# A change to a kernel

A Trainium2 kernel in Tile for eight cores. Each change is traced through the code before it is run; then its result is given, and at the end why.

## The inputs

From the reference program:

~~~python
D_MODEL = 2048
BATCH = 1
SEQ = 256
DEPTH = 1
D_MIX = D_MODEL
HEAD_DIM = 128
ATT_HEADS = (D_MIX // 2) // HEAD_DIM
D_ATT = ATT_HEADS * HEAD_DIM
D_RNN = D_MIX - D_ATT
RNN_BLOCKS = 8
RNN_BLOCK = D_RNN // RNN_BLOCKS
CONV_WIDTH = 4
LRU_C = 8.0
Q_BLOCK = 128
COL_Q = 0
COL_K = COL_Q + D_ATT
COL_V = COL_K + D_ATT
COL_F = COL_V + D_ATT
COL_RX = COL_F + ATT_HEADS
COL_RG = COL_RX + D_RNN
D_IN_PROJ = COL_RG + D_RNN
N_GROUPS = 4
EXPERTS_PER_GROUP = 8
N_EXPERTS = N_GROUPS * EXPERTS_PER_GROUP
TOP_K_INNER = 2
D_EXPERT = D_MODEL // 8
D_PLE = 256
FORGET_BIAS_INIT = 2.0
EPS = 1e-6
kernel_name = "hymba_fox_rglru_hmoe_layer"
~~~

The reference program's inputs, by name, type and shape, before any split over the cores:

~~~text
x: bfloat16 [1, 256, 2048]
p: bfloat16 [1, 1, 256, 256]
mix_norm: bfloat16 [1, 2048]
w_in: bfloat16 [1, 2048, 5128]
b_forget: bfloat16 [1, 8]
q_norm: bfloat16 [1, 128]
k_norm: bfloat16 [1, 128]
conv_w: bfloat16 [1, 4, 1024]
conv_b: bfloat16 [1, 1024]
w_rec_gate: bfloat16 [1, 8, 128, 128]
b_rec_gate: bfloat16 [1, 1024]
w_in_gate: bfloat16 [1, 8, 128, 128]
b_in_gate: bfloat16 [1, 1024]
lru_lambda: bfloat16 [1, 1024]
w_out: bfloat16 [1, 2048, 2048]
ffn_norm: bfloat16 [1, 2048]
w_router_group: bfloat16 [1, 2048, 4]
w_router_expert: bfloat16 [1, 2048, 32]
w_expert_gate: bfloat16 [1, 32, 2048, 256]
w_expert_up: bfloat16 [1, 32, 2048, 256]
w_expert_down: bfloat16 [1, 32, 256, 2048]
ple_norm: bfloat16 [1, 2048]
w_ple_gate: bfloat16 [1, 2048, 2048]
w_ple_up: bfloat16 [1, 256, 2048]
~~~

## The kernel

This version passes the check below. Parts that the changes do not touch are left out, as marked.

~~~python
import numpy as np
import concourse.bass as bass
from concourse import mybir
from concourse.replica_groups import get_cc_xor_peer_info, get_hbm_peer
RG = [list(range(8))]
BF = mybir.dt.bfloat16
FH = mybir.dt.float16
F32 = mybir.dt.float32
U32 = mybir.dt.uint32
I32 = mybir.dt.int32
AF = mybir.ActivationFunctionType
OP = mybir.AluOpType
AX = mybir.AxisListType
C8 = ("core_a", "core_b", "hbm")
SL = ("hbm", "core_a", "core_b")
EPS = 1e-6
MIX_SCALE = 1.0 / 64.0
CAP = 64
RW = 37
DEPTH = 4
LNEXP = "natural_log_exp_and_others"
EXPS = "exp_and_others"
# ... lines 23 to 42 left out
def col_slice(r):
    return (r % 2) * 4 + r // 2
def swap_with_pair(tc, nc, cc, dst, src, sem):
    for arm in tc.SwitchCoreId([mybir.EngineType.Pool], n=128):
        peer = get_hbm_peer(arm.pa)
        cc.remote_dma(dst, src, remote_sem=sem, pid=peer.peer_pid, routing_id=peer.peer_routing_id,
                      dma_engine_mask=peer.peer_dma_mask)
    cc.wait_inc(sem, 16, acquire=[dst])
def kernel(tc, ins, outs):
    nc = tc.nc
    ins = {k: v[tuple(slice(None) for _ in v.shape)] for k, v in ins.items()}
    out = outs[0]
    V, S, G, T = nc.vector, nc.scalar, nc.gpsimd, nc.tensor
    sync_dep = mybir.DependencyInfo(mybir.DependencyClass.Sync, mybir.DependencyReason.DATA)
    pid = nc.sync.partition_id()
    pidV = nc.vector.partition_id()
    pidG = nc.gpsimd.partition_id()
    with tc.sbuf_pool(name="w", bufs=1) as wp, tc.sbuf_pool(name="s", bufs=1) as sp, \
            tc.psum_pool(name="ps", bufs=1) as pp, \
            tc.manual_schedule():
        def ps(tag, shape, dt=F32, name=None):
            return pp.tile(shape, dt, tag=tag, name=name or ("ps_" + tag))
        def st(shape, dt=F32, name=None, tag=None):
            return sp.tile(shape, dt, name=name, tag=tag or name)
        mrall = wp.tile([128, 8, 256], FH, name="mrall")
        maall = wp.tile([128, 8, 256], FH, name="maall")
        rtall = wp.tile([128, 8, 2 * RW], F32, name="rtall")
        hall = [wp.tile([128, 8, 256], BF, name="hall%d" % t) for t in range(2)]
        yall = [wp.tile([128, 8, 256], BF, name="yall%d" % t) for t in range(2)]
        pall = [wp.tile([128, 8, 256], BF, name="pall%d" % t) for t in range(2)]
        pss = st([128, 8, 2], F32, "pss")
        rcs = st([128, 2], F32, "rcs")
        rcr = st([128, 2, 256], F32, "rcr")
        rcq = [st([128, 392], F32, "rcq%d" % t) for t in range(2)]
        bufs = [mrall, maall, rtall, pss, rcs, rcr] + hall + yall + pall + rcq
        with tc.collective(replica_groups=RG, shared_outs=[b[:] for b in bufs], sems=len(bufs) + 2) as cc:
            semi = iter(cc.sems)
            def gather(dst, src):
                s_ = next(semi)
                n = cc.remote_dma_broadcast_einops(dst, src, remote_sem=s_, repeat="R p f -> S p R f")
                return cc.wait_inc(s_, n, acquire=[dst])
            big = []
            def wload(o, i, after=None):
                d = nc.sync.dma_start(out=o, in_=i)
                if len(big) >= DEPTH:
                    tc.add_manual_dep(d.ins, big[-DEPTH].ins.name, sync_dep, reason="throttle")
                if after is not None:
                    tc.add_manual_dep(d.ins, after.ins.name, sync_dep, reason="exchange first")
                big.append(d)
                return d
# ... lines 93 to 97 left out
            e0 = wp.tile([128, 4096], BF, name="e0", tag="A0")
            x_sb = e0[:, 0:2048].rearrange("p (t c) -> p t c", t=2)
            e0f = e0[:, 2048:4096].bitcast(F32)
            e2 = wp.tile([128, 2048], F32, name="e2", tag="A2")
# ... lines 102 to 108 left out
            W2 = wp.tile([128, 8, 512], BF, name="W2", tag="A3")
            W1 = wp.tile([128, 8, 776], BF, name="W1", tag="A4")
            wo = wp.tile([128, 16, 256], BF, name="wo", tag="A5")
# ... lines 112 to 136 left out
            def sload(n):
                for _ in range(n):
                    o_i = next(small, None)
                    if o_i is not None:
                        ld(out=o_i[0], in_=o_i[1])
# ... lines 142 to 161 left out
            wgu = [wp.tile([128, 16, 512], BF, name="wgu%d" % g) for g in range(4)]
# ... lines 163 to 168 left out
            def stream(n, after=None):
                for _ in range(n):
                    if chunks:
                        wload(*chunks.pop(0), after=after)
                        after = None
            stream(8)
            def warm(bank, n, cols=256):
                w_ps = ps(bank, [128, cols], F32, "w_ps")
                for _ in range(n):
                    T.matmul(w_ps[:], identh[:], ntri[:, 0:cols], start=True, stop=True)
# ... lines 179 to 215 left out
            L = st([128, 2, 4 + RW], F32, "L")
            G.memset(L[:, :, 0:4], -1e30)
            xc = wp.tile([128, 2, 256], BF, name="xc")
# ... lines 219 to 224 left out
            wi_ps = ps("b4", [128, 128], F32, "wi_ps")
# ... lines 226 to 229 left out
            xhl = wp.tile([128, 2, 8, 256], FH, name="xhl", tag="A1")
# ... lines 231 to 234 left out
            sqb = wp.tile([128, 2, 1024], BF, name="sqb", tag="A6")
            sqj = st([128, 256], BF, "sqj")
            sqk = st([128, 128], BF, "sqk")
            rx_ps = ps("b4", [128, 2, 256], F32, "rx_ps")
            rg_ps = ps("b5", [128, 2, 256], F32, "rg_ps")
            tpx = {}
            def tp(j):
                tpx[j] = ps(("b0", "b1", "b6", "b7", "b2", "b3")[j % 6], [128, 256], BF, "tpx")
                for t in range(2):
                    T.transpose(tpx[j][:, t * 128:(t + 1) * 128], x_sb[:, t, j * 128:(j + 1) * 128], identb[:])
                S.activation(xh[:, j, :], tpx[j][:], AF.Copy, scale=gmix[:, j:j + 1])
            def tpl(j):
                V.scalar_tensor_tensor(out=xl[:, j, :], in0=tpx[j][:], scalar=gmix[:, j:j + 1], in1=xh[:, j, :],
                                       op0=OP.mult, op1=OP.subtract)
# ... lines 249 to 273 left out
            def mm2(hd, k):
                T.matmul(rx_ps[:, hd, :], W2[:, k, hd * 128:hd * 128 + 128], xh[:, k, :], start=(k == 0), stop=(k == 7))
                T.matmul(rg_ps[:, hd, :], W2[:, k, 256 + hd * 128:384 + hd * 128], xh[:, k, :], start=(k == 0), stop=(k == 7))
            for k in range(8):
                mm2(0, k)
            pv2_ps = ps("b2", [128, 32], BF, "pv2_ps")
            rb_ps = ps("b7", [128, 256], F32, "rb_ps")
            for k in range(8):
                mm2(1, k)
            for t in range(2):
                T.matmul(rb_ps[:, t * 128:(t + 1) * 128], onesf[:], dg[t][:], start=True, stop=True)
            rrow = e0f[:, 0:256]
            S.copy(rrow[:], rb_ps[:])
            snr = e2[:, 0:512].rearrange("p (a b) -> p a b", a=2)
            V.tensor_tensor(out=snr[:, 0, :].unsqueeze(1), in0=rx_ps[:, bass.ds(othV, 1), :], in1=rrow[:].unsqueeze(1), op=OP.mult)
            V.tensor_tensor(out=snr[:, 1, :].unsqueeze(1), in0=rg_ps[:, bass.ds(othV, 1), :], in1=rrow[:].unsqueeze(1), op=OP.mult)
            swap_with_pair(tc, nc, cc, rcr[:], snr[:], next(semi))
            rxs = e2[:, 1296:1555]
            gs = e2[:, 1556:1812]
            V.memset(rxs[:, 0:3], 0.0)
            V.tensor_tensor(out=rxs[:, 3:259].unsqueeze(1), in0=rx_ps[:, bass.ds(ownV, 1), :], in1=rrow[:].unsqueeze(1), op=OP.mult)
            V.tensor_tensor(out=gs[:].unsqueeze(1), in0=rg_ps[:, bass.ds(ownV, 1), :], in1=rrow[:].unsqueeze(1), op=OP.mult)
            T.transpose(pv2_ps[:], par2[:], identb[0:32, 0:32])
            pv = st([128, 32], F32, "pv")
# ... lines 298 to 316 left out
            def mm1(t, k):
                ts = slice(t * 128, (t + 1) * 128)
                T.matmul(qk_p[t][:], xh[:, k, ts], W1[:, k, 0:512], start=(k == 0), stop=False)
                T.matmul(vf_p[t][:], xh[:, k, ts], W1[:, k, 512:776], start=(k == 0), stop=False)
                T.matmul(qk_p[t][:], xl[:, k, ts], W1[:, k, 0:512], start=False, stop=(k == 7))
                T.matmul(vf_p[t][:, 256:264], xl[:, k, ts], W1[:, k, 768:776], start=False, stop=(k == 7))
            def qkview(ap, w):
                return ap.rearrange("p (j h c) -> p j h c", j=2, c=128)[:, :, bass.ds(w, 1), :]
            sent = {}
            def send_qkv(t):
                S.activation(snq[t][:, 0:256].rearrange("p (j h c) -> p j h c", j=2, h=1), qkview(qk_p[t][:], othS), AF.Copy, scale=rstd[:, t:t + 1])
                V.tensor_scalar(out=snq[t][:, 256:384], in0=vf_p[t][:, bass.ds(othV * 128, 128)], scalar1=rstd[:, t:t + 1], scalar2=None, op0=OP.mult)
                sent[t] = V.tensor_scalar(out=snq[t][:, 384:392], in0=vf_p[t][:, 256:264], scalar1=rstd[:, t:t + 1], scalar2=None, op0=OP.mult)
                return swap_with_pair(tc, nc, cc, rcq[t][:], snq[t][:], next(semi))
# ... lines 331 to 342 left out
            gt_ps = ps("b6", [128, 2, 256], F32, "gt_ps")
# ... lines 344 to 364 left out
            S.activation(s2[:], s2[:], AF.Ln, bias=tiny[:])
            S.activation(s2[:], s2[:], AF.Exp, scale=0.5)
            V.scalar_tensor_tensor(out=g3[:], in0=g3[:], scalar=1.0, in1=gsc[:], op0=OP.add, op1=OP.mult)
            iy = st([128, 256], F32, "iy", "T5")
# ... lines 369 to 371 left out
            z = st([128, 2], F32, "z")
            zt = st([128, 2], F32, "zt")
            lf = st([128, 2], F32, "lf")
            lfh = st([128, 2, 2, 128], FH, "lfh", "U2")
            ms = st([128, 4], F32, "ms")
            msr = st([128, 4], F32, "msr")
            vt = st([128, 2, 128], FH, "vt")
            qs = [st([128, 2, 128], F32, "qs%d" % t) for t in range(2)]
            qn = [st([128, 2, 128], F32, "qn%d" % t) for t in range(2)]
            kT = st([128, 256], F32, "kT", "U3")
            qT = st([128, 256], F32, "qT", "U4")
            PT = st([128, 3, 128], FH, "PT")
            ma = st([128, 256], FH, "ma")
            bfp = bfg[:, bass.ds(pidV, 1)]
            def recv_qkv(t):
# ... lines 387 to 390 left out
                V.scalar_tensor_tensor(out=sqk[:], in0=qs[t][:, 1, :], scalar=1.0, in1=qs[t][:, 1, :], op0=OP.mult, op1=OP.mult,
                                       accum_out=ms[:, 2 * t + 1:2 * t + 2])
                S.activation(sqj[:, 0:128], qs[t][:, 0, :], AF.Square, accum_out=ms[:, 2 * t:2 * t + 1])
                V.tensor_tensor(out=z[:, t:t + 1], in0=z[:, t:t + 1], in1=bfp, op=OP.add)
                S.activation(msr[:, 2 * t:2 * t + 2], ms[:, 2 * t:2 * t + 2], AF.Ln, scale=1.0 / 128, bias=epst[:])
                S.activation(zt[:, t:t + 1], z[:, t:t + 1], AF.Abs)
                S.activation(msr[:, 2 * t:2 * t + 2], msr[:, 2 * t:2 * t + 2], AF.Exp, scale=-0.5)
                S.activation(zt[:, t:t + 1], zt[:, t:t + 1], AF.Exp, scale=-1.0)
                V.scalar_tensor_tensor(out=vt[:, t, :], in0=vf_p[t][:, bass.ds(ownV * 128, 128)], scalar=rstd[:, t:t + 1],
                                       in1=rcq[t][:, 256:384], op0=OP.mult, op1=OP.add)
            def norm_qk(t):
                V.tensor_scalar(out=qn[t][:, 1, :], in0=qs[t][:, 1, :], scalar1=msr[:, 2 * t + 1:2 * t + 2], scalar2=None, op0=OP.mult)
                S.activation(qn[t][:, 0, :], qs[t][:, 0, :], AF.Copy, scale=msr[:, 2 * t:2 * t + 1])
                S.activation(zt[:, t:t + 1], zt[:, t:t + 1], AF.Ln, bias=1.0)
                tq = ps(("b7", "b5")[t], [128, 2, 128], F32, "tq%d" % t)
                for j in (1, 0):
                    T.transpose(tq[:, j, :], qn[t][:, j, :], identf[:])
                V.scalar_tensor_tensor(out=lf[:, t:t + 1], in0=z[:, t:t + 1], scalar=0.0, in1=zt[:, t:t + 1], op0=OP.min, op1=OP.subtract)
                V.tensor_scalar(out=lfh[:, t, 0, :], in0=onesf[:], scalar1=lf[:, t:t + 1], scalar2=None, op0=OP.mult)
                S.copy(kT[:, t * 128:(t + 1) * 128], tq[:, 1, :])
                V.tensor_scalar(out=qT[:, t * 128:(t + 1) * 128], in0=tq[:, 0, :], scalar1=qkg[:], scalar2=None, op0=OP.mult)
                V.scalar_tensor_tensor(out=lfh[:, t, 1, :], in0=onesf[:], scalar=lf[:, t:t + 1], in1=lfh[:, t, 0, :], op0=OP.mult, op1=OP.subtract)
            def logits(b):
                kk = 128 * (b + 1)
                lg = ps("b%d" % b, [128, kk], F32, "lg%d" % b)
                for i in range(2):
                    T.matmul(lg[:], lfh[:, 0, i, :], ntri[:, 0:kk], start=(i == 0), stop=False)
                T.matmul(lg[:, b * 128:kk], identb[:], maskb[:], start=False, stop=False)
                if b == 1:
                    for i in range(2):
                        T.matmul(lg[:, 128:256], lfh[:, 1, i, :], ntri[:, 0:128], start=False, stop=False)
                T.matmul(lg[:], qT[:, b * 128:(b + 1) * 128], kT[:, 0:kk], start=False, stop=True)
                return lg
            nm = [st([128, 1], F32, "nm%d" % b) for b in range(2)]
            rs = [st([128, 1], F32, "rs%d" % b) for b in range(2)]
            ri = [st([128, 1], F32, "ri%d" % b) for b in range(2)]
            pr = [st([128, 128 * (b + 1)], F32, "pr%d" % b) for b in range(2)]
            ph = [st([128, 128 * (b + 1)], FH, "ph%d" % b) for b in range(2)]
            def soft_max(b, lg):
                V.tensor_reduce(out=nm[b][:], in_=lg[:], axis=AX.X, op=OP.max, negate=True)
                S.activation(pr[b][:], lg[:], AF.Exp, bias=nm[b][:], accum_out=rs[b][:])
            def soft_div(b):
                V.reciprocal(ri[b][:], rs[b][:])
                V.tensor_scalar(out=ph[b][:], in0=pr[b][:], scalar1=ri[b][:], scalar2=None, op0=OP.mult)
                return ph[b]
            def attend(b, ph):
                pt_ps = ps("b6", [128, b + 1, 128], FH, "pt_ps%d" % b)
                for j in range(b + 1):
                    T.transpose(pt_ps[:, j, :], ph[:, j * 128:(j + 1) * 128], identh[:])
                S.copy(PT[:, b, :], pt_ps[:, 0, :])
                if b == 1:
                    V.tensor_copy(PT[:, 2, :], pt_ps[:, 1, :])
                at_ps = ps("b7", [128, 128], F32, "at_ps%d" % b)
                T.matmul(at_ps[:], vt[:, 0, :], PT[:, b, :], start=True, stop=(b == 0))
                if b == 1:
                    T.matmul(at_ps[:], vt[:, 1, :], PT[:, 2, :], start=False, stop=True)
                return V.tensor_scalar(out=ma[:, b * 128:(b + 1) * 128], in0=at_ps[:], scalar1=MIX_SCALE, scalar2=None, op0=OP.mult)
# ... lines 448 to 460 left out
            recv_qkv(1)
            soft_max(0, lg0)
            px_ps = ps("b4", [128, 528], BF, "px_ps")
            T.transpose(px_ps[:, 512:528], par3[:], identb[0:16, 0:16])
            for j in range(2):
                for t in range(2):
                    T.transpose(px_ps[:, j * 256 + t * 128:j * 256 + (t + 1) * 128], xc[:, t, j * 128:(j + 1) * 128], identb[:])
            warm("b6", 6)
            norm_qk(1)
            xcT = st([128, 2, 256], BF, "xcT")
            S.copy(xcT[:].rearrange("p a b -> p (a b)"), px_ps[:, 0:512])
            ph0 = soft_div(0)
            lg1 = logits(1)
            hoT = [ps("b%d" % (2 + j), [128, 256], F32, "hoT%d" % j) for j in range(2)]
            def out_rnn(rr):
                for r in rr:
                    for j in range(2):
                        T.matmul(hoT[j][:], wo[:, 8 + r, j * 128:(j + 1) * 128], mrall[:, r, :], start=(r == 0), stop=False)
            pt_ps = ps("b6", [128, 2, 128], FH, "pt_ps")
            T.transpose(pt_ps[:, 0, :], ph0[:], identh[:])
            soft_max(1, lg1)
            V.tensor_copy(PT[:, 0, :], pt_ps[:, 0, :])
            out_rnn(range(1))
            at0_ps = ps("b7", [128, 128], F32, "at0_ps")
            T.matmul(at0_ps[:], vt[:, 0, :], PT[:, 0, :], start=True, stop=True)
            V.tensor_scalar(out=ma[:, 0:128], in0=at0_ps[:], scalar1=MIX_SCALE, scalar2=None, op0=OP.mult)
            pv3 = st([128, 16], F32, "pv3")
            S.copy(pv3[:], px_ps[:, 512:528])
            ph1 = soft_div(1)
            out_rnn(range(1, 4))
            pt1_ps = ps("b6", [128, 2, 128], FH, "pt1_ps")
# ... lines 492 to 496 left out
            at1_ps = ps("b7", [128, 128], F32, "at1_ps")
# ... lines 498 to 512 left out
            def router(j, t):
                T.matmul(rl_ps[t][:, 0:36], hT[:, j, t * 128:(t + 1) * 128], wrf[:, j, :], start=(j == 0), stop=(j == 1))
# ... lines 515 to 523 left out
            for t in range(2):
                for j in range(2):
                    T.matmul(rl_ps[t][:, 36:37], hsq[:, j, t * 128:(t + 1) * 128], onesb[:, 0:1], start=(j == 0), stop=(j == 1))
            S.copy(rt[:, 0, :], rl_ps[0][:])
            rt_ready = V.tensor_copy(rt[:, 1, :], rl_ps[1][:])
            gather(rtall[:], rt[:].rearrange("p a b -> p (a b)"))
            for t in range(2):
                for j in range(2):
                    T.transpose(h1_ps[t][:, j * 128:(j + 1) * 128], hT[:, j, t * 128:(t + 1) * 128], identf[:])
                V.tensor_tensor(out=h1b[:, t, :], in0=h1_ps[t][:], in1=gff[:], op=OP.mult)
                gather(hall[t][:], h1b[:, t, :])
            warm("b7", 4)
            warm("b7", 26)
            stream(99, rt_ready)
            for g in range(4):
                a = wp.tile([128, 2, 2048], BF, name="wd%d" % g, tag="A%d" % g)
                wd.append(a)
            for pr_ in range(2):
                for ch in range(4):
                    cs = slice(ch * 512, ch * 512 + 512)
                    for g in (2 * pr_, 2 * pr_ + 1):
                        wload(wd[g][:, :, cs], wed[:, bass.ds(pid + 8 * g, 1), :, cs].rearrange("p e k d -> p (e k) d"))
            wpg = wp.tile([128, 16, 256], BF, name="wpg", tag="A4")
            def tail_loads():
                ld(out=p_sb[:], in_=ins["p"][0, 0].rearrange("(t p) c -> p t c", p=128))
                ld(out=wpu[:], in_=ins["w_ple_up"][0].rearrange("(k p) c -> p k c", p=128))
                for kg in range(4):
                    ks = slice(kg * 4, kg * 4 + 4)
                    wload(wpg[:, ks, :], ins["w_ple_gate"][0].rearrange("(k p) c -> p k c", p=128)[:, ks, :], after=y_ready[1] if kg == 1 else None)
            V.tensor_reduce(out=L[:, :, 4:], in_=rtall[:].rearrange("p r (t f) -> p t f r", t=2), axis=AX.X, op=OP.add)
            r1 = st([128, 2, 1], F32, "r1")
# ... lines 555 to 562 left out
            O = st([128, 2, 2, 32], F32, "O", "T8")
# ... lines 564 to 588 left out
            for _ in range(2):
                b_.append(lambda: V.tensor_tensor(out=r1t[:], in0=r1[:], in1=r1[:], op=OP.mult))
                b_.append(lambda: V.scalar_tensor_tensor(out=r1t[:], in0=r1t[:], scalar=-0.5, in1=r1x[:], op0=OP.mult, op1=OP.mult))
                b_.append(lambda: V.scalar_tensor_tensor(out=r1[:], in0=r1t[:], scalar=1.5, in1=r1[:], op0=OP.add, op1=OP.mult))
            b_.append(lambda: V.tensor_tensor(out=ge[:], in0=L[:, :, 4:8], in1=gmx[:, :, 0:1].to_broadcast([128, 2, 4]), op=OP.subtract))
            while a_ or b_:
                if a_:
                    a_.pop(0)()
                if b_:
                    b_.pop(0)()
            pos_ps = ps("b6", [128, 2, 32], F32, "pos_ps")
            T.matmul(pos_ps[:, 0, :], stri[:], sel[:, 0], start=True, stop=True)
            T.matmul(pos_ps[:, 1, :], onesb[:], sel[:, 0], start=True, stop=False)
            T.matmul(pos_ps[:, 1, :], stri[:], sel[:, 1], start=False, stop=True)
            gsum = st([128, 2], F32, "gsum")
            e21 = st([128, 2], F32, "e21")
            V.tensor_tensor(out=e21[:].unsqueeze(2), in0=mx[:, :, 1:2], in1=mx[:, :, 0:1], op=OP.subtract)
            for t in range(2):
                S.activation(ge[:, t, :], ge[:, t, :], AF.Exp, scale=r1[:, t, :], accum_out=gsum[:, t:t + 1])
            for t in range(2):
                S.activation(e21[:, t:t + 1], e21[:, t:t + 1], AF.Exp, scale=r1[:, t, :])
            warm("b7", 10)
            pmo = st([128, 2, 4], F32, "pmo")
            own4 = lambda ap: ap.rearrange("p t (g e) -> p t g e", g=4)[:, :, :, bass.ds(pidV, 1)]
            V.scalar_tensor_tensor(out=pmo[:].unsqueeze(3), in0=own4(pos_ps[:]), scalar=1.0, in1=own4(sel[:]), op0=OP.add, op1=OP.mult)
            S01 = st([128, 2, 4 * CAP], FH, "S01", "T0")
            Srs = st([128, 2, 4 * CAP], FH, "Srs", "T1")
            for t in range(2):
                V.tensor_tensor(out=S01[:, t].rearrange("p (g s) -> p g s", g=4), in0=iota1[:].unsqueeze(1).to_broadcast([128, 4, CAP]),
                                        in1=pmo[:, t].unsqueeze(2).to_broadcast([128, 4, CAP]), op=OP.is_equal)
            for t in range(2):
                V.tensor_scalar(out=Srs[:, t], in0=S01[:, t], scalar1=r1[:, t, :], scalar2=None, op0=OP.mult)
            xg = wp.tile([128, 16, 256], BF, name="xg", tag="A6")
            for jp in range(8):
                sj = col_slice(jp)
                gp = ps("b%d" % (jp % 4), [128, 2, 256], F32, "gp")
                for jj in range(2):
                    for t in range(2):
                        T.matmul(gp[:, jj, :], hall[t][:, jp, jj * 128:(jj + 1) * 128], Srs[:, t, :], start=(t == 0), stop=(t == 1))
                if jp % 2 == 0:
                    V.tensor_copy(xg[:, 2 * sj:2 * sj + 2, :], gp[:])
# ... lines 630 to 654 left out
            V.tensor_reduce(out=slot[:], in_=pv2[:].rearrange("p t (g e) -> p t e g", g=4), axis=AX.X, op=OP.add)
            slh = st([128, 2, 8], FH, "slh")
            V.tensor_copy(slh[:], slot[:])
            hid = []
            wsl = st([128, 256], F32, "wsl", "T2")
            ScT = wp.tile([128, 2, 8, 256], BF, name="ScT", tag="A5")
            def slot_weights():
                ws_ps = ps("b7", [128, 256], F32, "ws_ps")
                for t in range(2):
                    T.matmul(ws_ps[:], wl[:, t, :], S01[:, t, :], start=(t == 0), stop=(t == 1))
                S.copy(wsl[:], ws_ps[:])
            sc16 = mrall
            def select_bcast(r):
                sc_ps = ps("b%d" % (6 + (r // 2) % 2), [128, 2, 256], F32, "sc_ps")
                for rr in range(2):
                    for t in range(2):
                        T.matmul(sc_ps[:, rr, t * 128:(t + 1) * 128], slh[:, t, r + rr:r + rr + 1].to_broadcast([128, 128]), identh[:], start=True, stop=True)
                S.copy(sc16[:, r:r + 2, :], sc_ps[:])
            def select_t(r):
                for hf in range(2):
                    V.tensor_scalar(out=ScT[:, hf, r:r + 2, :], in0=sc16[:, r:r + 2, :], scalar1=iop1[:, hf:hf + 1], scalar2=None, op0=OP.is_equal)
# ... lines 676 to 691 left out
            yb = [hall[i][:].rearrange("p r f -> p (r f)") for i in range(2)]
            semy = [next(semi), next(semi)]
            y_ready = {}
            def down(pr_, chs):
                for ch in chs:
                    dn = ps("b%d" % ch, [128, 512], F32, "dn")
                    for ft in range(2):
                        for q in range(2):
                            g = 2 * pr_ + q
                            T.matmul(dn[q * 64:(q + 1) * 64, :], hid[g][:, ft, :], wd[g][:, ft, ch * 512:(ch + 1) * 512], start=(ft == 0), stop=(ft == 1))
                    s0 = 2 * ((2 * ch) % 4) + (2 * ch) // 4
                    yo = yb[pr_].rearrange("p (s c) -> p s c", s=8)
                    dv = dn[:].rearrange("p (s c) -> p s c", s=2)
                    if ch == 3:
                        y_ready[pr_] = V.tensor_copy(yo[:, s0, :], dv[:, 0, :])
                        S.copy(yo[:, s0 + 2, :], dv[:, 1, :])
                    elif ch in ((1, 2), (0, 2))[pr_]:
                        S.copy(yo[:, s0:s0 + 3:2, :], dv)
                    else:
                        V.tensor_copy(yo[:, s0:s0 + 3:2, :], dv)
                if chs[-1] == 3:
                    n = cc.remote_dma_broadcast_einops(yall[pr_][:], yb[pr_].rearrange("p (s c) -> p s c", s=8), remote_sem=semy[pr_], rearrange="R p S c -> S p R c")
                    cc.wait_inc(semy[pr_], n, acquire=[yall[pr_][:]])
            gateup(0)
            gateup(1)
# ... lines 717 to 725 left out
            down(0, (2, 3))
            down(1, (0, 1, 2, 3))
            tail_loads()
            moT = [ps("b%d" % (6 + j), [128, 256], F32, "moT%d" % j) for j in range(2)]
            def combine(pr_, j):
                for r in range(8):
                    T.matmul(moT[j][:], yall[pr_][:, r, j * 128:(j + 1) * 128], ScT[:, pr_, r, :], start=False, stop=(pr_ == 1 and r == 7))
            for j in range(2):
                T.matmul(moT[j][:], identf[:], hT[:, j, :], start=True, stop=False)
            pT = st([128, 2, 256], BF, "pT")
            pT_ps = ps("b4", [128, 2, 256], BF, "pT_ps")
            for t in range(2):
                for j in range(2):
                    T.transpose(pT_ps[:, j, t * 128:(t + 1) * 128], p_sb[:, t, j * 128:(j + 1) * 128], identb[:])
            S.copy(pT[:], pT_ps[:])
            combine(0, 0)
            combine(0, 1)
            pu = st([128, 2, 256], F32, "pu")
            pu_ps = ps("b5", [128, 2, 256], F32, "pu_ps")
            for t in range(2):
                for j in range(2):
                    T.matmul(pu_ps[:, t, :], pT[:, j, t * 128:(t + 1) * 128], wpu[:, j, :], start=(j == 0), stop=(j == 1))
            S.mul(pu[:], pu_ps[:], 0.5)
            tail = wp.tile([128, 2, 256], F32, name="tail", tag="A6")
            h2T = tail[:]
            h2sq = st([128, 2, 256], BF, "h2sq", "T6")
            for j in range(2):
                combine(1, j)
            for j in range(2):
                pay = st([128, 256], BF, "pay%d" % j, "T%d" % (4 + j))
                V.tensor_scalar(out=pay[:], in0=moT[j][:], scalar1=pv3[:, j:j + 1], scalar2=None, op0=OP.mult)
                gather(pall[j][:], pay[:])
                S.activation(h2sq[:, j, :], moT[j][:], AF.Square, scale=2048.0 ** -0.5)
            ss_ps = ps("b2", [128, 2], F32, "ss_ps")
            for t in range(2):
                for j in range(2):
                    T.matmul(ss_ps[:, t:t + 1], h2sq[:, j, t * 128:(t + 1) * 128], onesb[:, 0:1], start=(j == 0), stop=(j == 1))
            ss2 = st([128, 2], F32, "ss2")
            V.tensor_scalar(out=ss2[:], in0=ss_ps[:], scalar1=EPS / 8, scalar2=None, op0=OP.add)
            gather(pss[:], ss2[:])
            V.tensor_copy(h2T[:, 0, :], moT[0][:])
            S.copy(h2T[:, 1, :], moT[1][:])
            pgs = [ps("b%d" % (4 + t), [128, 256], F32, "pg%d" % t) for t in range(2)]
            def ple(j, t):
                for r in range(8):
                    T.matmul(pgs[t][:], pall[j][:, r, t * 128:(t + 1) * 128], wpg[:, 2 * col_slice(r) + j, :], start=(j == 0 and r == 0), stop=(j == 1 and r == 7))
            h2_ps = ps("b0", [128, 2, 256], F32, "h2_ps")
            for t in range(2):
                for j in range(2):
                    T.transpose(h2_ps[:, t, j * 128:(j + 1) * 128], h2T[:, j, t * 128:(t + 1) * 128], identf[:])
            ple(0, 0)
            ple(0, 1)
            ple(1, 0)
            ple(1, 1)
            s3x = st([128, 2], F32, "s3x")
            s3t = st([128, 2], F32, "s3t")
            s3 = st([128, 2], F32, "s3")
            V.tensor_reduce(out=s3x[:], in_=pss[:].rearrange("p r t -> p t r"), axis=AX.X, op=OP.add)
            V.tensor_scalar(out=s3[:].bitcast(U32), in0=s3x[:].bitcast(U32), scalar1=1, scalar2=None, op0=OP.logical_shift_right)
            V.tensor_scalar(out=s3[:].bitcast(I32), in0=s3[:].bitcast(I32), scalar1=-1.0, scalar2=float(0x5F3759DF), op0=OP.mult, op1=OP.add)
            for it in range(2):
                V.tensor_tensor(out=s3t[:], in0=s3[:], in1=s3[:], op=OP.mult)
                V.scalar_tensor_tensor(out=s3t[:], in0=s3t[:], scalar=(-0.5, -0.25)[it], in1=s3x[:], op0=OP.mult, op1=OP.mult)
                V.scalar_tensor_tensor(out=s3[:], in0=s3t[:], scalar=(1.5, 0.75)[it], in1=s3[:], op0=OP.add, op1=OP.mult)
            fin = [b_[:].bitcast(BF) for b_ in (mrall, maall)]
            tts = [st([128, 256], F32, "tt%d" % t, "qs%d" % t) for t in range(2)]
            for t in range(2):
                S.activation(tts[t][:], pgs[t][:], AF.Tanh, scale=s3[:, t:t + 1])
                V.scalar_tensor_tensor(out=tts[t][:], in0=tts[t][:], scalar=1.0, in1=pu[:, t, :], op0=OP.add, op1=OP.mult)
                V.tensor_tensor(out=fin[t][:, 0, :], in0=tts[t][:], in1=h2_ps[:, t, :], op=OP.add)
                s_ = next(semi)
                for arm in tc.SwitchCoreId([mybir.EngineType.Pool], n=128):
                    rank = arm.logical % 8
                    if rank:
                        to = get_cc_xor_peer_info(arm.logical, rank)
                        cc.remote_dma(fin[t][:, rank, :], fin[t][:, 0, :], remote_sem=s_, pid=to.peer_pid, routing_id=to.peer_routing_id,
                                      dma_engine_mask=to.peer_dma_mask)
                    else:
                        n = sum(bin(get_cc_xor_peer_info(arm.logical + r, r).peer_dma_mask).count("1") for r in range(1, 8))
                        cc.wait_inc(s_, n, acquire=[fin[t]])
                for hh in range(2):
                    nc.sync.dma_start(out=out[0, t * 128:(t + 1) * 128, hh * 1024:hh * 1024 + 1024].rearrange("p (i c) -> p i c", i=4),
                                                       in_=fin[t].rearrange("p (i h) c -> p h i c", h=2)[:, hh])
~~~

## The check

Each version is built for the chip and then run in the instruction-level simulator with its race detector on. The run must end, and the outputs must be finite and agree with the reference within bounds. A version can fail by a data race, a semaphore race, a deadlock, NaN or inf, wrong values, a read of memory that it has not written, or a refusal by the build. The simulator fills memory that was never written with NaN and refuses most reads of bytes that still belong to an earlier tile. Tile gives a tile its slot at its first write; tiles of one tag take their slots in the order in which the code first writes them, while other ready work may be reordered; a deadlock over slots is found when the kernel is built.

## Change 1, to the kernel above

~~~diff
--- before.py
+++ after.py
@@ -72,7 +72,7 @@
         pall = [wp.tile([128, 8, 256], BF, name="pall%d" % t) for t in range(2)]
         pss = st([128, 8, 2], F32, "pss")
         rcs = st([128, 2], F32, "rcs")
-        rcr = st([128, 2, 256], F32, "rcr")
+        rcr = st([128, 2, 256], FH, "rcr")
         rcq = [st([128, 392], F32, "rcq%d" % t) for t in range(2)]
         bufs = [mrall, maall, rtall, pss, rcs, rcr] + hall + yall + pall + rcq
         with tc.collective(replica_groups=RG, shared_outs=[b[:] for b in bufs], sems=len(bufs) + 2) as cc:
@@ -284,7 +284,7 @@
                 T.matmul(rb_ps[:, t * 128:(t + 1) * 128], onesf[:], dg[t][:], start=True, stop=True)
             rrow = e0f[:, 0:256]
             S.copy(rrow[:], rb_ps[:])
-            snr = e2[:, 0:512].rearrange("p (a b) -> p a b", a=2)
+            snr = e2[:, 0:256].bitcast(FH).rearrange("p (a b) -> p a b", a=2)
             V.tensor_tensor(out=snr[:, 0, :].unsqueeze(1), in0=rx_ps[:, bass.ds(othV, 1), :], in1=rrow[:].unsqueeze(1), op=OP.mult)
             V.tensor_tensor(out=snr[:, 1, :].unsqueeze(1), in0=rg_ps[:, bass.ds(othV, 1), :], in1=rrow[:].unsqueeze(1), op=OP.mult)
             swap_with_pair(tc, nc, cc, rcr[:], snr[:], next(semi))
@@ -372,7 +372,7 @@
             z = st([128, 2], F32, "z")
             zt = st([128, 2], F32, "zt")
             lf = st([128, 2], F32, "lf")
-            lfh = st([128, 2, 2, 128], FH, "lfh", "U2")
+            lfh = st([128, 2, 2], FH, "lfh")
             ms = st([128, 4], F32, "ms")
             msr = st([128, 4], F32, "msr")
             vt = st([128, 2, 128], FH, "vt")
@@ -398,27 +398,28 @@
                 S.activation(zt[:, t:t + 1], zt[:, t:t + 1], AF.Exp, scale=-1.0)
                 V.scalar_tensor_tensor(out=vt[:, t, :], in0=vf_p[t][:, bass.ds(ownV * 128, 128)], scalar=rstd[:, t:t + 1],
                                        in1=rcq[t][:, 256:384], op0=OP.mult, op1=OP.add)
-            def norm_qk(t):
+            def norm_qk(t, between=lambda: None):
                 V.tensor_scalar(out=qn[t][:, 1, :], in0=qs[t][:, 1, :], scalar1=msr[:, 2 * t + 1:2 * t + 2], scalar2=None, op0=OP.mult)
                 S.activation(qn[t][:, 0, :], qs[t][:, 0, :], AF.Copy, scale=msr[:, 2 * t:2 * t + 1])
                 S.activation(zt[:, t:t + 1], zt[:, t:t + 1], AF.Ln, bias=1.0)
+                between()
                 tq = ps(("b7", "b5")[t], [128, 2, 128], F32, "tq%d" % t)
                 for j in (1, 0):
                     T.transpose(tq[:, j, :], qn[t][:, j, :], identf[:])
                 V.scalar_tensor_tensor(out=lf[:, t:t + 1], in0=z[:, t:t + 1], scalar=0.0, in1=zt[:, t:t + 1], op0=OP.min, op1=OP.subtract)
-                V.tensor_scalar(out=lfh[:, t, 0, :], in0=onesf[:], scalar1=lf[:, t:t + 1], scalar2=None, op0=OP.mult)
+                V.tensor_copy(lfh[:, t, 0:1], lf[:, t:t + 1])
+                V.tensor_tensor(out=lfh[:, t, 1:2], in0=lf[:, t:t + 1], in1=lfh[:, t, 0:1], op=OP.subtract)
                 S.copy(kT[:, t * 128:(t + 1) * 128], tq[:, 1, :])
                 V.tensor_scalar(out=qT[:, t * 128:(t + 1) * 128], in0=tq[:, 0, :], scalar1=qkg[:], scalar2=None, op0=OP.mult)
-                V.scalar_tensor_tensor(out=lfh[:, t, 1, :], in0=onesf[:], scalar=lf[:, t:t + 1], in1=lfh[:, t, 0, :], op0=OP.mult, op1=OP.subtract)
             def logits(b):
                 kk = 128 * (b + 1)
                 lg = ps("b%d" % b, [128, kk], F32, "lg%d" % b)
                 for i in range(2):
-                    T.matmul(lg[:], lfh[:, 0, i, :], ntri[:, 0:kk], start=(i == 0), stop=False)
+                    T.matmul(lg[:], lfh[:, 0, i:i + 1].to_broadcast([128, 128]), ntri[:, 0:kk], start=(i == 0), stop=False)
                 T.matmul(lg[:, b * 128:kk], identb[:], maskb[:], start=False, stop=False)
                 if b == 1:
                     for i in range(2):
-                        T.matmul(lg[:, 128:256], lfh[:, 1, i, :], ntri[:, 0:128], start=False, stop=False)
+                        T.matmul(lg[:, 128:256], lfh[:, 1, i:i + 1].to_broadcast([128, 128]), ntri[:, 0:128], start=False, stop=False)
                 T.matmul(lg[:], qT[:, b * 128:(b + 1) * 128], kT[:, 0:kk], start=False, stop=True)
                 return lg
             nm = [st([128, 1], F32, "nm%d" % b) for b in range(2)]
@@ -428,6 +429,7 @@
             ph = [st([128, 128 * (b + 1)], FH, "ph%d" % b) for b in range(2)]
             def soft_max(b, lg):
                 V.tensor_reduce(out=nm[b][:], in_=lg[:], axis=AX.X, op=OP.max, negate=True)
+            def soft_exp(b, lg):
                 S.activation(pr[b][:], lg[:], AF.Exp, bias=nm[b][:], accum_out=rs[b][:])
             def soft_div(b):
                 V.reciprocal(ri[b][:], rs[b][:])
@@ -466,7 +468,7 @@
                 for t in range(2):
                     T.transpose(px_ps[:, j * 256 + t * 128:j * 256 + (t + 1) * 128], xc[:, t, j * 128:(j + 1) * 128], identb[:])
             warm("b6", 6)
-            norm_qk(1)
+            norm_qk(1, lambda: soft_exp(0, lg0))
             xcT = st([128, 2, 256], BF, "xcT")
             S.copy(xcT[:].rearrange("p a b -> p (a b)"), px_ps[:, 0:512])
             ph0 = soft_div(0)
@@ -479,6 +481,7 @@
             pt_ps = ps("b6", [128, 2, 128], FH, "pt_ps")
             T.transpose(pt_ps[:, 0, :], ph0[:], identh[:])
             soft_max(1, lg1)
+            soft_exp(1, lg1)
             V.tensor_copy(PT[:, 0, :], pt_ps[:, 0, :])
             out_rnn(range(1))
             at0_ps = ps("b7", [128, 128], F32, "at0_ps")
@@ -532,17 +535,21 @@
                     T.transpose(h1_ps[t][:, j * 128:(j + 1) * 128], hT[:, j, t * 128:(t + 1) * 128], identf[:])
                 V.tensor_tensor(out=h1b[:, t, :], in0=h1_ps[t][:], in1=gff[:], op=OP.mult)
                 gather(hall[t][:], h1b[:, t, :])
-            warm("b7", 4)
-            warm("b7", 26)
+            moT = [ps("b%d" % (6 + j), [128, 256], F32, "moT%d" % j) for j in range(2)]
+            for j in range(2):
+                T.matmul(moT[j][:], identf[:], hT[:, j, :], start=True, stop=False)
+            warm("b4", 22)
             stream(99, rt_ready)
+            def pair_cols(ap):
+                return ap.rearrange("p k (h s c) -> p k h s c", h=2, s=4)
             for g in range(4):
                 a = wp.tile([128, 2, 2048], BF, name="wd%d" % g, tag="A%d" % g)
                 wd.append(a)
             for pr_ in range(2):
                 for ch in range(4):
-                    cs = slice(ch * 512, ch * 512 + 512)
                     for g in (2 * pr_, 2 * pr_ + 1):
-                        wload(wd[g][:, :, cs], wed[:, bass.ds(pid + 8 * g, 1), :, cs].rearrange("p e k d -> p (e k) d"))
+                        ft, ss_ = ch % 2, slice(2 * (ch // 2), 2 * (ch // 2) + 2)
+                        wload(pair_cols(wd[g][:])[:, ft, :, ss_, :], pair_cols(wed[:, bass.ds(pid + 8 * g, 1), :, :].rearrange("p e k d -> p (e k) d"))[:, ft, :, ss_, :])
             wpg = wp.tile([128, 16, 256], BF, name="wpg", tag="A4")
             def tail_loads():
                 ld(out=p_sb[:], in_=ins["p"][0, 0].rearrange("(t p) c -> p t c", p=128))
@@ -596,7 +603,7 @@
                     a_.pop(0)()
                 if b_:
                     b_.pop(0)()
-            pos_ps = ps("b6", [128, 2, 32], F32, "pos_ps")
+            pos_ps = ps("b5", [128, 2, 32], F32, "pos_ps")
             T.matmul(pos_ps[:, 0, :], stri[:], sel[:, 0], start=True, stop=True)
             T.matmul(pos_ps[:, 1, :], onesb[:], sel[:, 0], start=True, stop=False)
             T.matmul(pos_ps[:, 1, :], stri[:], sel[:, 1], start=False, stop=True)
@@ -607,7 +614,7 @@
                 S.activation(ge[:, t, :], ge[:, t, :], AF.Exp, scale=r1[:, t, :], accum_out=gsum[:, t:t + 1])
             for t in range(2):
                 S.activation(e21[:, t:t + 1], e21[:, t:t + 1], AF.Exp, scale=r1[:, t, :])
-            warm("b7", 10)
+            warm("b4", 8)
             pmo = st([128, 2, 4], F32, "pmo")
             own4 = lambda ap: ap.rearrange("p t (g e) -> p t g e", g=4)[:, :, :, bass.ds(pidV, 1)]
             V.scalar_tensor_tensor(out=pmo[:].unsqueeze(3), in0=own4(pos_ps[:]), scalar=1.0, in1=own4(sel[:]), op0=OP.add, op1=OP.mult)
@@ -616,8 +623,8 @@
             for t in range(2):
                 V.tensor_tensor(out=S01[:, t].rearrange("p (g s) -> p g s", g=4), in0=iota1[:].unsqueeze(1).to_broadcast([128, 4, CAP]),
                                         in1=pmo[:, t].unsqueeze(2).to_broadcast([128, 4, CAP]), op=OP.is_equal)
-            for t in range(2):
-                V.tensor_scalar(out=Srs[:, t], in0=S01[:, t], scalar1=r1[:, t, :], scalar2=None, op0=OP.mult)
+            S.activation(Srs[:, 0], S01[:, 0], AF.Copy, scale=r1[:, 0, :])
+            V.tensor_scalar(out=Srs[:, 1], in0=S01[:, 1], scalar1=r1[:, 1, :], scalar2=None, op0=OP.mult)
             xg = wp.tile([128, 16, 256], BF, name="xg", tag="A6")
             for jp in range(8):
                 sj = col_slice(jp)
@@ -659,13 +666,13 @@
             wsl = st([128, 256], F32, "wsl", "T2")
             ScT = wp.tile([128, 2, 8, 256], BF, name="ScT", tag="A5")
             def slot_weights():
-                ws_ps = ps("b7", [128, 256], F32, "ws_ps")
+                ws_ps = ps("b3", [128, 256], F32, "ws_ps")
                 for t in range(2):
                     T.matmul(ws_ps[:], wl[:, t, :], S01[:, t, :], start=(t == 0), stop=(t == 1))
                 S.copy(wsl[:], ws_ps[:])
             sc16 = mrall
             def select_bcast(r):
-                sc_ps = ps("b%d" % (6 + (r // 2) % 2), [128, 2, 256], F32, "sc_ps")
+                sc_ps = ps("b%d" % (r // 2), [128, 2, 256], F32, "sc_ps")
                 for rr in range(2):
                     for t in range(2):
                         T.matmul(sc_ps[:, rr, t * 128:(t + 1) * 128], slh[:, t, r + rr:r + rr + 1].to_broadcast([128, 128]), identh[:], start=True, stop=True)
@@ -698,17 +705,12 @@
                     for ft in range(2):
                         for q in range(2):
                             g = 2 * pr_ + q
-                            T.matmul(dn[q * 64:(q + 1) * 64, :], hid[g][:, ft, :], wd[g][:, ft, ch * 512:(ch + 1) * 512], start=(ft == 0), stop=(ft == 1))
-                    s0 = 2 * ((2 * ch) % 4) + (2 * ch) // 4
-                    yo = yb[pr_].rearrange("p (s c) -> p s c", s=8)
-                    dv = dn[:].rearrange("p (s c) -> p s c", s=2)
-                    if ch == 3:
-                        y_ready[pr_] = V.tensor_copy(yo[:, s0, :], dv[:, 0, :])
-                        S.copy(yo[:, s0 + 2, :], dv[:, 1, :])
-                    elif ch in ((1, 2), (0, 2))[pr_]:
-                        S.copy(yo[:, s0:s0 + 3:2, :], dv)
+                            T.matmul(dn[q * 64:(q + 1) * 64, :].rearrange("p (h c) -> p h c", h=2), hid[g][:, ft, :], pair_cols(wd[g][:])[:, ft, :, ch, :], start=(ft == 0), stop=(ft == 1))
+                    yo = yb[pr_][:, ch * 512:(ch + 1) * 512]
+                    if ch in ((1, 2), (0, 2))[pr_]:
+                        S.copy(yo, dn[:])
                     else:
-                        V.tensor_copy(yo[:, s0:s0 + 3:2, :], dv)
+                        y_ready[pr_] = V.tensor_copy(yo, dn[:])
                 if chs[-1] == 3:
                     n = cc.remote_dma_broadcast_einops(yall[pr_][:], yb[pr_].rearrange("p (s c) -> p s c", s=8), remote_sem=semy[pr_], rearrange="R p S c -> S p R c")
                     cc.wait_inc(semy[pr_], n, acquire=[yall[pr_][:]])
@@ -726,26 +728,23 @@
             down(0, (2, 3))
             down(1, (0, 1, 2, 3))
             tail_loads()
-            moT = [ps("b%d" % (6 + j), [128, 256], F32, "moT%d" % j) for j in range(2)]
             def combine(pr_, j):
                 for r in range(8):
                     T.matmul(moT[j][:], yall[pr_][:, r, j * 128:(j + 1) * 128], ScT[:, pr_, r, :], start=False, stop=(pr_ == 1 and r == 7))
-            for j in range(2):
-                T.matmul(moT[j][:], identf[:], hT[:, j, :], start=True, stop=False)
             pT = st([128, 2, 256], BF, "pT")
             pT_ps = ps("b4", [128, 2, 256], BF, "pT_ps")
             for t in range(2):
                 for j in range(2):
                     T.transpose(pT_ps[:, j, t * 128:(t + 1) * 128], p_sb[:, t, j * 128:(j + 1) * 128], identb[:])
             S.copy(pT[:], pT_ps[:])
-            combine(0, 0)
-            combine(0, 1)
             pu = st([128, 2, 256], F32, "pu")
             pu_ps = ps("b5", [128, 2, 256], F32, "pu_ps")
             for t in range(2):
                 for j in range(2):
                     T.matmul(pu_ps[:, t, :], pT[:, j, t * 128:(t + 1) * 128], wpu[:, j, :], start=(j == 0), stop=(j == 1))
             S.mul(pu[:], pu_ps[:], 0.5)
+            combine(0, 0)
+            combine(0, 1)
             tail = wp.tile([128, 2, 256], F32, name="tail", tag="A6")
             h2T = tail[:]
             h2sq = st([128, 2, 256], BF, "h2sq", "T6")
@@ -753,9 +752,10 @@
                 combine(1, j)
             for j in range(2):
                 pay = st([128, 256], BF, "pay%d" % j, "T%d" % (4 + j))
-                V.tensor_scalar(out=pay[:], in0=moT[j][:], scalar1=pv3[:, j:j + 1], scalar2=None, op0=OP.mult)
+                S.activation(pay[:], moT[j][:], AF.Copy, scale=pv3[:, j:j + 1])
                 gather(pall[j][:], pay[:])
-                S.activation(h2sq[:, j, :], moT[j][:], AF.Square, scale=2048.0 ** -0.5)
+                V.tensor_copy(h2T[:, j, :], moT[j][:])
+                V.scalar_tensor_tensor(out=h2sq[:, j, :], in0=h2T[:, j, :], scalar=1.0 / 2048, in1=h2T[:, j, :], op0=OP.mult, op1=OP.mult)
             ss_ps = ps("b2", [128, 2], F32, "ss_ps")
             for t in range(2):
                 for j in range(2):
@@ -763,19 +763,18 @@
             ss2 = st([128, 2], F32, "ss2")
             V.tensor_scalar(out=ss2[:], in0=ss_ps[:], scalar1=EPS / 8, scalar2=None, op0=OP.add)
             gather(pss[:], ss2[:])
-            V.tensor_copy(h2T[:, 0, :], moT[0][:])
-            S.copy(h2T[:, 1, :], moT[1][:])
             pgs = [ps("b%d" % (4 + t), [128, 256], F32, "pg%d" % t) for t in range(2)]
-            def ple(j, t):
-                for r in range(8):
+            def ple(j, t, rr=range(8)):
+                for r in rr:
                     T.matmul(pgs[t][:], pall[j][:, r, t * 128:(t + 1) * 128], wpg[:, 2 * col_slice(r) + j, :], start=(j == 0 and r == 0), stop=(j == 1 and r == 7))
             h2_ps = ps("b0", [128, 2, 256], F32, "h2_ps")
             for t in range(2):
                 for j in range(2):
                     T.transpose(h2_ps[:, t, j * 128:(j + 1) * 128], h2T[:, j, t * 128:(t + 1) * 128], identf[:])
             ple(0, 0)
-            ple(0, 1)
+            ple(0, 1, range(4))
             ple(1, 0)
+            ple(0, 1, range(4, 8))
             ple(1, 1)
             s3x = st([128, 2], F32, "s3x")
             s3t = st([128, 2], F32, "s3t")
@@ -783,26 +782,29 @@
             V.tensor_reduce(out=s3x[:], in_=pss[:].rearrange("p r t -> p t r"), axis=AX.X, op=OP.add)
             V.tensor_scalar(out=s3[:].bitcast(U32), in0=s3x[:].bitcast(U32), scalar1=1, scalar2=None, op0=OP.logical_shift_right)
             V.tensor_scalar(out=s3[:].bitcast(I32), in0=s3[:].bitcast(I32), scalar1=-1.0, scalar2=float(0x5F3759DF), op0=OP.mult, op1=OP.add)
-            for it in range(2):
-                V.tensor_tensor(out=s3t[:], in0=s3[:], in1=s3[:], op=OP.mult)
-                V.scalar_tensor_tensor(out=s3t[:], in0=s3t[:], scalar=(-0.5, -0.25)[it], in1=s3x[:], op0=OP.mult, op1=OP.mult)
-                V.scalar_tensor_tensor(out=s3[:], in0=s3t[:], scalar=(1.5, 0.75)[it], in1=s3[:], op0=OP.add, op1=OP.mult)
+            s3y = st([128, 2], F32, "s3y")
+            V.tensor_tensor(out=s3t[:], in0=s3[:], in1=s3[:], op=OP.mult)
+            V.tensor_scalar(out=s3y[:], in0=s3[:], scalar1=0.1875, scalar2=None, op0=OP.mult)
+            V.tensor_tensor(out=s3t[:], in0=s3t[:], in1=s3x[:], op=OP.mult)
+            V.scalar_tensor_tensor(out=s3t[:], in0=s3t[:], scalar=-10.0 / 3, in1=s3t[:], op0=OP.add, op1=OP.mult)
+            V.scalar_tensor_tensor(out=s3[:], in0=s3t[:], scalar=5.0, in1=s3y[:], op0=OP.add, op1=OP.mult)
             fin = [b_[:].bitcast(BF) for b_ in (mrall, maall)]
             tts = [st([128, 256], F32, "tt%d" % t, "qs%d" % t) for t in range(2)]
             for t in range(2):
                 S.activation(tts[t][:], pgs[t][:], AF.Tanh, scale=s3[:, t:t + 1])
                 V.scalar_tensor_tensor(out=tts[t][:], in0=tts[t][:], scalar=1.0, in1=pu[:, t, :], op0=OP.add, op1=OP.mult)
                 V.tensor_tensor(out=fin[t][:, 0, :], in0=tts[t][:], in1=h2_ps[:, t, :], op=OP.add)
-                s_ = next(semi)
-                for arm in tc.SwitchCoreId([mybir.EngineType.Pool], n=128):
-                    rank = arm.logical % 8
+            semf = [next(semi), next(semi)]
+            for arm in tc.SwitchCoreId([mybir.EngineType.Pool, mybir.EngineType.SP], n=128):
+                rank = arm.logical % 8
+                for t in range(2):
                     if rank:
                         to = get_cc_xor_peer_info(arm.logical, rank)
-                        cc.remote_dma(fin[t][:, rank, :], fin[t][:, 0, :], remote_sem=s_, pid=to.peer_pid, routing_id=to.peer_routing_id,
+                        cc.remote_dma(fin[t][:, rank, :], fin[t][:, 0, :], remote_sem=semf[t], pid=to.peer_pid, routing_id=to.peer_routing_id,
                                       dma_engine_mask=to.peer_dma_mask)
                     else:
                         n = sum(bin(get_cc_xor_peer_info(arm.logical + r, r).peer_dma_mask).count("1") for r in range(1, 8))
-                        cc.wait_inc(s_, n, acquire=[fin[t]])
-                for hh in range(2):
-                    nc.sync.dma_start(out=out[0, t * 128:(t + 1) * 128, hh * 1024:hh * 1024 + 1024].rearrange("p (i c) -> p i c", i=4),
-                                                       in_=fin[t].rearrange("p (i h) c -> p h i c", h=2)[:, hh])
+                        cc.wait_inc(semf[t], n, acquire=[fin[t]])
+                        for hh in range(2):
+                            nc.sync.dma_start(out=out[0, t * 128:(t + 1) * 128, hh * 1024:hh * 1024 + 1024].rearrange("p (i c) -> p i c", i=4),
+                                              in_=fin[t].rearrange("p (i h) c -> p h i c", h=2)[:, hh])
~~~

### Trace

1. Hunks in order.
 - `rcr` and its source `snr` become FH; `snr` now lies on `e2[:, 0:256]`.
 - `lfh` shrinks to [128,2,2] and leaves tag U2; `logits` broadcasts it.
 - `soft_max` is split and `soft_exp(0, lg0)` runs inside `norm_qk(1)`.
 - `moT` (b6, b7) opens after the hall gathers; warm goes to b4, `pos_ps` to b5, `ws_ps` to b3, `sc_ps` to b0..b3.
 - `wd` loads and `down` use column pairs.
 - `Srs[:, 0]` and `pay` move to ScalarE; `h2T` is copied early and squared on VectorE.
 - `combine(0, ·)` follows `pu`; `ple(0, 1)` is split.
 - The rsqrt refinement changes.
 - The last exchange is one switch over Pool and SP, with the output DMAs inside it.

2. `rcr`: do both sides agree? `e2[:, 0:256]` is 1024 bytes per partition, hence 512 fp16 values, rearranged to [2,256]. `rcr` is [128,2,256] FH, so sizes and dtype match and the remote DMA casts nothing. Both VectorE writers go to SBUF, one tensor input from PSUM each. `rxs` starts at column 1296, clear of it. The reader of `rcr` is left out; an FH SBUF input on VectorE is legal. Normalised projections fit fp16, with rounding near 5e-4.

3. `lfh`: who writes it before `logits`? `V.tensor_copy(lfh[:, t, 0:1], lf[:, t:t + 1])` writes the high part, then the subtraction writes the low part from `lf` and that same high part. For t=0 and t=1 this fills all four entries. Earlier, `onesf*lf` gave every column the same value; a step-0 broadcast to [128,128] gives the same stationary matrix. The form already stands in `select_bcast` with `slh`, and step 0 is inside the column-step range the Trainium skill gives for fast weight load. Values are equal.

4. `soft_exp`: is `nm[0]` or `rs[0]` read too early? `soft_max(0, lg0)` precedes `norm_qk(1)`, whose callback runs the Exp; `soft_div(0)` comes after and reads `rs[0]`. ScalarE waits for a VectorE reduce that is already earlier in VectorE's order, so no cycle forms. For b=1 the call follows at once. lg0 holds b0 slightly longer, while lg1 is in b1 and hoT in b2 and b3.

5. `moT`: does anything write b6 or b7 while it is open? It is first written after the h1 reads and last read by the `pay` and `h2T` operations. Printed users of those tags in between were `warm("b7")`, `pos_ps`, `sc_ps` and `ws_ps`, all moved. `down` uses b0..b3, `pT_ps` b4, `pu_ps` b5. The banks inside `gateup` and several omitted stretches are not visible and nothing is concluded from them.

6. Accumulation in `moT`: `start=True` clears bits of its own bank only, per the Trainium skill's PSUM page. No printed matmul enters b6 or b7 before `combine`, so bits stay set and `start=False` adds onto hT. `stop` falls at pr_=1, r=7. hT is complete, being read by the h1 transposes already.

7. New bank sharing: `select_bcast(r)` with r=0,2,4,6 gives b0,b1,b2,b3. Each `sc_ps` is copied in the same call, `ws_ps` too, and `dn` inside its loop pass. A later tile of the tag therefore waits only on copies written earlier in the code. `pos_ps` in b5 is read by `pmo` soon after; warm in b4 has no reader.

8. `wd` loads: ch=0..3 gives (ft, s) = (0,0:2), (1,0:2), (0,2:4), (1,2:4). With both halves h this covers all 2×2048 columns, none twice. Source and destination are both [128,2,2,256]. `down` at ch reads `[:, ft, :, ch, :]`, [128,2,256], into `dn` seen as [64,2,256].

9. Do the blocks land in the same y slots? Old ch=0 sent blocks 0,1 to slots 0,2; ch=2 sent blocks 4,5 to slots 1,3; so block b went to 2(b%4)+b//4. New ch takes blocks ch and 4+ch to slots 2ch and 2ch+1, the same map: ch=1 gives block 1 to 2 and 5 to 3; ch=3 gives 3 to 6 and 7 to 7. `y_ready[1]` is set at ch=1 and again at ch=3, before `tail_loads`.

10. ScalarE moves: `r1[:, 0, :]` and `pv3[:, j:j + 1]` are [128,1] F32 scales, legal. In the tail, ScalarE reads `moT[j]` for `pay` while VectorE copies it: could they collide in the bank? Tile serialises two engines on one bank of a tile. The square is then (h2T/2048)·h2T, equal to the old Square with scale 2048^-0.5. `tail` in A6 is first written after xg's consumers.

11. `ple`: `pgs[1]` sees j=0 r=0..3, then r=4..7, then j=1 r=0..7; start once, stop at the last. `ple(1, 0)` between them writes only `pgs[0]` in b4, another bank. No bits are lost.

12. Refinement: with t = y²x, the result is (t² − 10t/3 + 5)·0.1875·y, which is half of y(15−10t+3t²)/8. The old second pass also carried the half (0.75, −0.25). A first guess off by 3.4% leaves about 2.5·0.034³ ≈ 1e-4, small beside bf16. `s3y` is written before its read and before `s3` is overwritten.

13. Last exchange: `semf` takes two semaphores, as the two old loop trips did, so 16 still suffice. A nonzero rank sends t=0 then t=1; rank 0 waits n on `semf[0]`, issues two DMAs, then waits on `semf[1]`. Senders wait for nothing of this block on rank 0, so no cycle arises. `acquire=[fin[t]]` precedes the SP reads, and both engines take the switch.

14. Could a remote write hit `mrall` on rank 0 while it is still `sc16`? A sender needs rank 0's `pay`, which needs `combine`, which needs ScT, written from `sc16`; rank 0's reads are over. maall's consumers end before rank 0's hall sends as well.

15. Other ranks no longer write `out`. Formerly their slots 1..7 held leftovers of mrall and maall, not results, so a passing check could not have compared those copies. The printed lines show only rank 0 collecting all eight shards.

16. Weighing: no printed fault stands. The riskiest new access is the long-lived `moT` in b6 and b7, closed in the printed lines by the moves of `pos_ps`, `sc_ps`, `ws_ps` and warm; next is the SP output DMA inside the switch, closed by `cc.wait_inc(semf[t], n, acquire=[fin[t]])`. Should it fail, a slot deadlock through an unseen user of b6 or b7 is likeliest. A pass is forecast.

Verdict before the run: it passes the check (chance of passing: 81 in 100).

### Result

The version passed the check.

## Why change 1 passed

A near version was refused by the build:

~~~text
AssertionError: scalar_tensor_tensor: in0 and in1 cannot both be in PSUM; an instruction reads at most one non-scalar input from PSUM (copy one to SBUF first)
~~~

From that version to this one:

~~~diff
--- before.py
+++ after.py
@@ -549,5 +549,6 @@
                 for ch in range(4):
                     for g in (2 * pr_, 2 * pr_ + 1):
-                        wload(pair_cols(wd[g][:])[:, :, :, ch, :], pair_cols(wed[:, bass.ds(pid + 8 * g, 1), :, :].rearrange("p e k d -> p (e k) d"))[:, :, :, ch, :])
+                        ft, ss_ = ch % 2, slice(2 * (ch // 2), 2 * (ch // 2) + 2)
+                        wload(pair_cols(wd[g][:])[:, ft, :, ss_, :], pair_cols(wed[:, bass.ds(pid + 8 * g, 1), :, :].rearrange("p e k d -> p (e k) d"))[:, ft, :, ss_, :])
             wpg = wp.tile([128, 16, 256], BF, name="wpg", tag="A4")
             def tail_loads():
@@ -754,6 +755,6 @@
                 S.activation(pay[:], moT[j][:], AF.Copy, scale=pv3[:, j:j + 1])
                 gather(pall[j][:], pay[:])
-                V.scalar_tensor_tensor(out=h2sq[:, j, :], in0=moT[j][:], scalar=1.0 / 2048, in1=moT[j][:], op0=OP.mult, op1=OP.mult)
                 V.tensor_copy(h2T[:, j, :], moT[j][:])
+                V.scalar_tensor_tensor(out=h2sq[:, j, :], in0=h2T[:, j, :], scalar=1.0 / 2048, in1=h2T[:, j, :], op0=OP.mult, op1=OP.mult)
             ss_ps = ps("b2", [128, 2], F32, "ss_ps")
             for t in range(2):
~~~

The place where the near version broke is the square for the final norm. It moved from ScalarE, whose `S.activation(h2sq[:, j, :], moT[j][:], AF.Square, ...)` took one tensor input, to a VectorE `scalar_tensor_tensor` that names its operand twice.

The near version passed `moT[j][:]` as both `in0` and `in1`. `moT` is a PSUM tile, and the build refused it: "in0 and in1 cannot both be in PSUM". This version first writes `V.tensor_copy(h2T[:, j, :], moT[j][:])`. It then squares `h2T[:, j, :]`, a view of `tail` from the SBUF pool `wp`, so neither tensor input is in PSUM. The copy precedes its reader in the code, and Tile tracks that dependency.

The deciding rule comes from the message. The Trainium skill's PSUM page agrees and adds that a second PSUM tensor input is read as zeros with no error. Such a kernel on the chip was not run here. The regrouped `wd` loads also differ between the two versions, but the message does not concern them.

The values stay the same: `1.0 / 2048` times h2T squared equals the old Square with scale `2048.0 ** -0.5`.

The trace in hindsight. The forecast was right. Step 10 decided it: it follows `moT[j]` into `h2T` and squares the copy, though it never applies the one-PSUM-input limit to that instruction. Step 2 states that count only for the `snr` writers.

Step 13 is false in "rank 0 waits n on `semf[0]`, issues two DMAs, then waits on `semf[1]`". `cc.wait_inc` here only declares the count and holds no engine; the output DMAs wait, because they read the acquired `fin[t]`.

The recounts hold: 14 buffers plus 2 give 16 semaphores, and the slot map and refinement formula are right. Step 14's words on maall and step 7's r values rest on left-out lines. The pass settles, for the simulator, step 5's doubt about unseen users of b6 and b7.

To carry over. When an elementwise step moves from a one-input ScalarE activation to a two-input VectorE instruction, check which memory each tensor input lies in: at most one may be PSUM, even when both name the same tile.
